# A change to a kernel

A Trainium2 kernel in Tile. Each change is traced through the code before it is run; then its result is given, and at the end why.

## The inputs

From the reference program:

~~~python
D_MODEL = 1024
BATCH = 1
SEQ = 2048
DEPTH = 2
N_A_LAYERS = DEPTH // 2
N_B_LAYERS = DEPTH - N_A_LAYERS
EPS = 1e-6
CHUNK = 128
A_WIDTH = 2 * D_MODEL
A_GROUP_WIDTH = 256
A_GROUPS = A_WIDTH // A_GROUP_WIDTH
HEAD_DIM = 128
DILATED_GROUPS = ((128, 1), (512, 4), (2048, 16))
N_GROUPS = len(DILATED_GROUPS)
Q_HEADS_PER_GROUP = D_MODEL // HEAD_DIM
KV_HEADS_PER_GROUP = 2
Q_PER_KV = Q_HEADS_PER_GROUP // KV_HEADS_PER_GROUP
N_Q_HEADS = N_GROUPS * Q_HEADS_PER_GROUP
N_KV_HEADS = N_GROUPS * KV_HEADS_PER_GROUP
B_WIDTH = Q_HEADS_PER_GROUP * HEAD_DIM
BAND = 128
kernel_name = "yoco_gmlp_dilated_hybrid"
_drawn_inputs = setup_inputs
def setup_inputs(seed: int = 0) -> dict:
    key = jax.random.key(seed)
    ks = jax.random.split(key, 24)
    nrm = lambda k, shape, sc: jax.random.normal(k, shape, jnp.float32) * sc
    D = D_MODEL
    return {
        "x": nrm(ks[0], (BATCH, SEQ, D), 1.0),
        "c": nrm(ks[1], (BATCH, D), 1.0),
        "a_ada_w": nrm(ks[2], (N_A_LAYERS, D, 3 * D), 0.5 * D ** -0.5),
        "a_ada_b": nrm(ks[3], (N_A_LAYERS, 3 * D), 0.01),
        "a_norm_g": 1.0 + nrm(ks[4], (N_A_LAYERS, D), 0.05),
        "a_w_in": nrm(ks[5], (N_A_LAYERS, D, 3 * A_WIDTH), D ** -0.5),
        "a_sgu_g": 1.0 + nrm(ks[6], (N_A_LAYERS, A_WIDTH), 0.05),
        "a_w_spatial": nrm(ks[7], (N_A_LAYERS, A_GROUPS, CHUNK, CHUNK), 0.5 * CHUNK ** -0.5),
        "a_b_spatial": 1.0 + nrm(ks[8], (N_A_LAYERS, A_GROUPS, CHUNK), 0.01),
        "a_w_out": nrm(ks[9], (N_A_LAYERS, A_WIDTH, D), A_WIDTH ** -0.5),
        "kv_ada_w": nrm(ks[10], (D, 2 * D), 0.5 * D ** -0.5),
        "kv_ada_b": nrm(ks[11], (2 * D,), 0.01),
        "kv_norm_g": 1.0 + nrm(ks[12], (D,), 0.05),
        "w_kv": nrm(ks[13], (D, 2 * N_KV_HEADS * HEAD_DIM), D ** -0.5),
        "k_norm_g": 1.0 + nrm(ks[14], (HEAD_DIM,), 0.05),
        "b_ada_w": nrm(ks[15], (N_B_LAYERS, D, 3 * D), 0.5 * D ** -0.5),
        "b_ada_b": nrm(ks[16], (N_B_LAYERS, 3 * D), 0.01),
        "b_norm_g": 1.0 + nrm(ks[17], (N_B_LAYERS, D), 0.05),
        "b_w_in": nrm(ks[18], (N_B_LAYERS, D, N_Q_HEADS * HEAD_DIM + B_WIDTH), D ** -0.5),
        "b_q_norm_g": 1.0 + nrm(ks[19], (N_B_LAYERS, HEAD_DIM), 0.05),
        "b_w_out": nrm(ks[20], (N_B_LAYERS, B_WIDTH, D), B_WIDTH ** -0.5),
    }
def setup_inputs(seed=0):
    import zlib
    import numpy as np
    out = dict(_drawn_inputs(seed))
    spreads = {}
    factors = {'a_ada_b': 8.0,
     'a_norm_g': 5.043,
     'a_sgu_g': 8.0,
     'a_b_spatial': 8.0,
     'kv_ada_b': 8.0,
     'kv_norm_g': 8.0,
     'k_norm_g': 8.0,
     'b_ada_b': 8.0,
     'b_norm_g': 8.0,
     'b_q_norm_g': 8.0}
    for name, (base, spread) in spreads.items():
        noise = np.random.default_rng([zlib.crc32(name.encode()), seed]).standard_normal(out[name].shape)
        drawn = base * np.exp(spread * noise) if base else spread * noise
        out[name] = __import__('jax').numpy.asarray(drawn.astype(out[name].dtype))
    for name, factor in factors.items():
        out[name] = (out[name] * factor).astype(out[name].dtype)
    return out
~~~

## The kernel

This version passes the check below. Parts that the changes do not touch are left out, as marked.

~~~python
from contextlib import ExitStack
import numpy as np
import concourse.bacc as bacc
import concourse.bass as bass
import concourse.tile as tile
from concourse import mybir
from concourse.bass_utils import run_bass_kernel_spmd
from concourse.masks import make_identity
from concourse._compat import with_exitstack
F32 = mybir.dt.float32
F32R = mybir.dt.float32r
AF = mybir.ActivationFunctionType
ALU = mybir.AluOpType
AX = mybir.AxisListType
P = 128
D = 1024
S = 2048
AW = 2048
NQ = 4
TPQ = 4
QT = TPQ * P
NT = S // P
KT = D // P
EPS = 1e-6
NH = 24
DIL = (1, 4, 16)
BIG = 1.0e30
@with_exitstack
def trunk(ctx, tc, out, x, c, a_ada_w, a_ada_b, a_norm_g, a_w_in, a_sgu_g, a_w_spatial,
          a_b_spatial, a_w_out, kv_ada_w, kv_ada_b, kv_norm_g, w_kv, k_norm_g, b_ada_w,
          b_ada_b, b_norm_g, b_w_in, b_q_norm_g, b_w_out, dbg=None):
    nc = tc.nc
    x = x[0]
    out = out[0]
    a_w_in = a_w_in[0]
    a_w_out = a_w_out[0]
    b_w_in = b_w_in[0]
    b_w_out = b_w_out[0]
    cp = ctx.enter_context(tc.tile_pool(name="cp", bufs=1))
    big = ctx.enter_context(tc.tile_pool(name="big", bufs=6))
    wp = ctx.enter_context(tc.tile_pool(name="wp", bufs=8))
    rp = ctx.enter_context(tc.tile_pool(name="rp", bufs=6))
    xp = ctx.enter_context(tc.tile_pool(name="xp", bufs=4))
    ep = ctx.enter_context(tc.tile_pool(name="ep", bufs=6))
    bp = ctx.enter_context(tc.tile_pool(name="bp", bufs=2))
    sp = ctx.enter_context(tc.tile_pool(name="sp", bufs=4))
    tp = ctx.enter_context(tc.tile_pool(name="tp", bufs=8))
    ap_ = ctx.enter_context(tc.tile_pool(name="ap", bufs=2))
    ps = ctx.enter_context(tc.tile_pool(name="ps", bufs=4, space=bass.MemoryType.PSUM))
    dp = ctx.enter_context(tc.tile_pool(name="dp", bufs=1, space=bass.MemoryType.DRAM))
    x1d = dp.tile([S, D], F32, name="x1d")
    kvd = dp.tile([S, 3, 512], F32, name="kvd")
    qd = [dp.tile([S, 2, 520], F32, name=f"qd{g}") for g in range(3)]
    od = [dp.tile([S, D], F32, name=f"od{g}") for g in range(3)]
    std = [dp.tile([S, 16], F32, name=f"std{g}") for g in range(3)]
    zd = dp.tile([S, D], F32, name="zd")
# ... lines 57 to 63 stand in the diff
        for _ in range(n):
            if not fillers:
                return
            g = fillers.pop(0)
            try:
                next(g)
                fillers.append(g)
            except StopIteration:
                pass
    rate = [0, 0]
    def tick(part=1.0):
        rate[1] += rate[0] * part
        n = int(rate[1])
        rate[1] -= n
        fill(n)
    def drain():
        while fillers:
            fill(1)
    def evt(name, dt=F32):
        return ep.tile([P, 512], dt, tag="ev", name=name)
    def pst(name, tag="a"):
        return ps.tile([P, 512], F32, tag=tag, name=name)
    ident = cp.tile([P, P], F32, name="ident")
    make_identity(nc, ident)
    ones = cp.tile([P, 1], F32, name="ones")
    nc.vector.memset(ones, 1.0)
    mhalf = cp.tile([P, 16], F32, name="mhalf")
    nc.vector.memset(mhalf, -0.5)
    def columns(rows, nm):
        vec = evt(f"vec{nm}")
        nc.vector.memset(vec[:, 0:P], 0.0)
        off, o = [], 0
        for r in rows:
            n = r.shape[0] // P
            nc.sync.dma_start(vec[o:o + n, 0:P], r.rearrange("(k p) -> k p", p=P))
            off.append(o)
            o += n
        pv = pst(f"pv{nm}")
        nc.tensor.transpose(pv[:, 0:P], vec[:, 0:P], ident)
        t = cp.tile([P, o], F32, name=f"cols{nm}")
        nc.vector.tensor_copy(t, pv[:, 0:o])
        return [t[:, i:i + r.shape[0] // P] for i, r in zip(off, rows)]
    def load_x(t):
        xt = xp.tile([P, D], F32, tag="xin", name=f"x_{t}")
        nc.sync.dma_start(xt, x[t * P:(t + 1) * P, :])
        return xt
    xts = [load_x(0)]
    c_c, ang_c, aab_c = columns([c[0], a_norm_g[0], a_ada_b[0, 0:2 * D]], "a")
    sc = cp.tile([P, KT], F32, name="sc")
    nc.scalar.activation(sc, c_c, AF.Silu)
    xts += [load_x(t) for t in range(1, TPQ)]
    late = {}
    def late_constants():
        kg, bg, kb, bb, sgu, kn, qn = columns(
            [kv_norm_g, b_norm_g[0], kv_ada_b, b_ada_b[0, 0:2 * D], a_sgu_g[0], k_norm_g,
             b_q_norm_g[0]], "b")
        late.update(kg=kg, bg=bg, kb=kb, bb=bb, sgu=sgu)
        gqk = cp.tile([P, 1], F32, name="gqk")
        nc.vector.tensor_scalar(gqk, kn, qn, float(P) ** -0.5, ALU.mult, ALU.mult)
        b_s = cp.tile([P, 8, P], F32, name="b_s")
        nc.sync.dma_start(b_s, a_b_spatial.rearrange("o g t -> o (g t)").broadcast_to([P, 8 * P])
                          .rearrange("p (g t) -> p g t", g=8))
        late.update(gqk=gqk, b_s=b_s)
    dist = cp.tile([P, 256], F32, name="dist")
    nc.gpsimd.iota(dist, pattern=[[1, 256]], base=-P, channel_multiplier=-1,
                   allow_small_or_imprecise_dtypes=True)
    nc.gpsimd.affine_select(dist, dist, pattern=[[-1, 256]], compare_op=ALU.is_ge,
                            fill=-BIG, base=P, channel_multiplier=1)
    nc.gpsimd.affine_select(dist, dist, pattern=[[1, 256]], compare_op=ALU.is_ge,
                            fill=-BIG, base=0, channel_multiplier=-1)
    slopes = cp.tile([P, NH], F32, name="slopes")
    for h in range(NH):
        nc.gpsimd.memset(slopes[:, h:h + 1], 2.0 ** (-8.0 * (h + 1) / NH) * DIL[h // 8])
    upto = cp.tile([P, P], F32, name="upto")
    nc.gpsimd.memset(upto, 1.0)
    nc.gpsimd.affine_select(upto, upto, pattern=[[1, P]], compare_op=ALU.is_ge, fill=0.0, base=0,
                            channel_multiplier=-1)
    def ada_acc(res, w, c0, nm):
        acc = evt(f"acc_{nm}")
        for k in range(KT):
# ... lines 144 to 159 left out
    def delayed(gen):
        for _ in gen:
            for job in later:
                job[0] -= 1
            while later and later[0][0] <= 0:
                later.pop(0)[1]()
            yield
        while later:
            yield
            later.pop(0)[1]()
    def ada_col(dst, w, c0, bo, nm):
        for h in range(2):
            res = []
            yield from ada_acc(res, w, c0 + h * 512, f"{nm}{h}")
# ... lines 174 to 178 left out
    def ada_affine(dst, w, bo, go, nm):
        yield from ada_col(dst[1], w, 0, bo[:, 0:KT], nm + "sh")
        yield from ada_col(dst[0], w, D, bo[:, KT:2 * KT], nm + "sc")
        later.append([2, lambda: nc.vector.scalar_tensor_tensor(dst[0], dst[0], 1.0, go, ALU.add, ALU.mult)])
    def ada_gate(w, b, i, nm):
        for h in range(2):
            res = []
            cs = slice(h * 512, (h + 1) * 512)
            yield from ada_acc(res, w, 2 * D + h * 512, f"{nm}{h}")
# ... lines 188 to 192 left out
            nc.sync.dma_start(gd[i:i + 1, cs], row)
# ... lines 194 to 202 left out
    def split(hi, lo, src):
        nc.scalar.activation(hi, src, AF.Copy)
        nc.vector.tensor_tensor(lo, src, hi.bitcast(F32), ALU.subtract)
    def wunits(w, k0, n0, nm, nk=KT, ordered=False):
        us = []
        for kk in range(nk):
            u = wp.tile([P, 2, 512], F32R, tag="w", name=f"w_{nm}{kk}")
            raw = rp.tile([P, 512], F32, tag="raw", name=f"raw_{nm}{kk}")
            ld = nc.sync.dma_start(raw, w[(k0 + kk) * P:(k0 + kk + 1) * P, n0:n0 + 512])
            last_ld[0] = ld
            if ordered:
                tc.keep_in_program_order(ld)
            split(u[:, 0, :], u[:, 1, :], raw)
            us.append(u)
        return us
    last_mm, last_ld = [None], [None]
    stores = []
    def store_late(n):
        for s in stores:
            s[0] += 1
        with tc.issue_after(last_ld[0].ins):
            while stores and stores[0][0] >= n:
# ... lines 225 to 228 left out
    def dense(hs, w, n0, nm, evac, early=None, ready=None):
        pts = {}
        for kh, (hh, hl) in enumerate(hs):
            us = wunits(w, kh * KT, n0, f"{nm}_{kh}_") if ready is None else ready
            if len(us) < KT:
                us = us + wunits(w, len(us), n0, f"{nm}_{kh}b_", KT - len(us))
            for pr in range(2):
# ... lines 236 to 238 left out
                for k in range(KT):
                    for t in (2 * pr, 2 * pr + 1):
                        sl = slice(t * P, (t + 1) * P)
                        mm3(pts[t], hh[:, k, sl], hl[:, k, sl], us[k],
# ... lines 243 to 248 left out
                    for t in (2 * pr, 2 * pr + 1):
                        evac(t, pts[t])
    def dense_f(hh, hl, w, n0, nm, evac):
        pts = [pst(f"pd_{nm}_{i}", "d") for i in range(2)]
        for kk in range(0, KT, 4):
            for j in range(0, 4, 2):
                u = wp.tile([P, 2, 2, 256], F32R, tag="w", name=f"w_{nm}{kk + j}")
                raw = rp.tile([P, 2, 256], F32, tag="raw", name=f"raw_{nm}{kk + j}")
                nc.sync.dma_start(
                    raw, w[(kk + j) * P:(kk + j + 2) * P, n0:n0 + 256].rearrange("(k p) n -> p k n", p=P))
                split(u[:, 0], u[:, 1], raw)
                for k in (kk + j, kk + j + 1):
                    for i in range(2):
                        wh = u[:, 0, k % 2, i * P:(i + 1) * P]
                        wl = u[:, 1, k % 2, i * P:(i + 1) * P]
                        nc.tensor.matmul(pts[i], wh, hh[:, k, :], start=k == 0, stop=False)
                        nc.tensor.matmul(pts[i], wh, hl[:, k, :], start=False, stop=False)
                        nc.tensor.matmul(pts[i], wl, hh[:, k, :], start=False, stop=k == KT - 1)
                    tick(0.25)
        for i in range(2):
            evac(i, pts[i])
    def block_of(b):
        return (b_w_in, b * D) if b < 4 else (a_w_in, AW + (b - 4) * D)
    def combine_weights(blocks, where):
        todo = [(b, k) for b in blocks for k in range(4)]
        quads = {}
        def load(i):
            b, k = todo[i]
            w, n0 = block_of(b)
            q = quads[i] = []
            for r in range(2):
                if where == "sums" or where == "both" and i % 2:
                    t = [sum_tile(f"cw{b}{k}{r}{c}")[:, 0:512] for c in range(2)]
                    for c in range(2):
                        nc.sync.dma_start(t[c], w[(4 * r + k) * P:(4 * r + k + 1) * P,
                                                  n0 + c * 512:n0 + (c + 1) * 512])
                else:
                    t = xp.tile([P, 2, 512], F32, tag="xin", name=f"cw{b}{k}{r}")
                    nc.sync.dma_start(t, w[(4 * r + k) * P:(4 * r + k + 1) * P, n0:n0 + D]
                                      .rearrange("p (c n) -> p c n", c=2))
                    t = [t[:, c, :] for c in range(2)]
                q += t
        def combine(i):
            t1, t3, t4, t2 = quads[i]
            e = nc.vector if where == "sums" else nc.gpsimd
            e.tensor_tensor(t1, t3, t1, ALU.subtract)
            e.tensor_tensor(t3, t2, t3, ALU.subtract)
            e.tensor_tensor(t2, t2, t1, ALU.subtract)
            e.tensor_tensor(t4, t4, t2, ALU.subtract)
        def store(i):
            b, k = todo[i]
            t1, t3, t4, t2 = quads.pop(i)
            for j, t in enumerate((t1, t2, t3, t4)):
                nc.sync.dma_start(wt[b][j][k * P:(k + 1) * P, :], t)
            if k == 3:
                combined.add(b)
        for i in range(len(todo) + 2):
            if 0 <= i - 2:
                store(i - 2)
            yield
            if i < len(todo):
                with tc.issue_after(last_ld[0].ins):
                    load(i)
            yield
            if 0 <= i - 1 < len(todo):
                combine(i - 1)
            yield
    combined = set()
    flip = [False]
    jobs, wo = [], {}
    def presplit():
        us, raws = {}, {}
        for i in range(2 * KT + 2):
            if i >= 2:
                nc.sync.dma_start(wod[(i - 2) // KT, (i - 2) % KT], us.pop(i - 2).bitcast(F32))
            if i < 2 * KT:
                n, kk = divmod(i, KT)
                raws[i] = rp.tile([P, 512], F32, tag="raw", name=f"rawo{n}{kk}")
                nc.sync.dma_start(raws[i], b_w_out[kk * P:(kk + 1) * P, n * 512:(n + 1) * 512])
            if 1 <= i <= 2 * KT:
                us[i - 1] = wp.tile([P, 2, 512], F32R, tag="w", name=f"wos{i - 1}")
                split(us[i - 1][:, 0, :], us[i - 1][:, 1, :], raws.pop(i - 1))
            yield
    def combine_out():
        for h in range(2):
            for k in range(4):
                q = []
                for r in range(2):
                    t = wp.tile([P, 2, 512], F32, tag="w", name=f"co{h}{k}{r}")
                    nc.sync.dma_start(t, a_w_out[(8 * h + 4 * r + k) * P:(8 * h + 4 * r + k + 1) * P, :]
                                      .rearrange("p (c n) -> p c n", c=2))
                    q += [t[:, c, :] for c in range(2)]
                yield
                yield
                t1, t3, t4, t2 = q
                for o, a, b in ((t1, t3, t1), (t3, t2, t3), (t2, t2, t1), (t4, t4, t2)):
                    nc.vector.tensor_tensor(o, a, b, ALU.subtract)
                yield
                for i, t in enumerate((t1, t2, t3, t4)):
                    u = wp.tile([P, 2, 512], F32R, tag="w", name=f"cs{h}{k}{i}")
                    split(u[:, 0, :], u[:, 1, :], t)
                    yield
                    nc.sync.dma_start(wtd[h, i, k], u.bitcast(F32))
    def y_parts(mt):
        return [{"11": m[:, 0:4, 0:256], "12": m[:, 4:8, 0:256],
                 "21": m[:, 0:4, 256:512], "22": m[:, 4:8, 256:512]} for m in mt]
    def y_op(Q, n):
        return big.tile([P, 2, 2, 4, 256], F32R, tag="big", name=f"yo{Q}{n}")
    def y_sums(f):
        nc.vector.tensor_tensor(f["21"], f["21"], f["22"], ALU.add)
        nc.vector.tensor_tensor(f["11"], f["21"], f["11"], ALU.subtract)
# ... lines 360 to 373 stand in the diff
        def product(pts, a, w, first, then, at=None, rows=()):
            for h in range(2):
                us = nxt.pop() if nxt else weights(w, h)
                if h:
                    store_late(0)
                todo = [(k, i) for k in range(4) for i in range(2)]
                if h in rows:
                    todo.sort(key=lambda ki: ki[1])
                for n, (k, i) in enumerate(todo):
                    sl = slice(i * P, (i + 1) * P)
                    mm3(pts[i], ops[a][:, h, 0, k, sl], ops[a][:, h, 1, k, sl], us[k],
                        first and h + k == 0, h == 1 and k == 3, True)
                    if n % 2 == 0:
                        continue
# ... lines 388 to 393 stand in the diff
            ops[n] = y_op(Q, n)
            for h in range(2):
                split(ops[n][:, h, 0], ops[n][:, h, 1], fs[h][src])
        def add(o, p, q):
            for i in range(2):
                nc.vector.tensor_tensor(o[i][:, 0:512], p[i], q[i][:, 0:512], ALU.add)
        def copy(pts, t):
            for i in range(2):
                nc.scalar.activation(t[i][:, 0:512], pts[i], AF.Copy)
            return t
        product(x, "11", "11", True, lambda: weights("21", 0), rows=(1,))
        u = copy(x, [sum_tile(f"ou{Q}{i}") for i in range(2)])
        operand("s4", "12")
        product(x, "12", "21", False, lambda: weights("22", 0), rows=(0, 1))
        for i in range(2):
            evac(i, 0, x[i], None)
        operand("s2", "11")
        product(y, "s4", "22", True, lambda: weights("t2", 0))
        q = copy(y, [sum_tile(f"oq{Q}{i}") for i in range(2)])
        operand("s1", "21")
        for f in fs:
            nc.vector.tensor_tensor(f["11"], f["22"], f["11"], ALU.subtract)
        operand("s3", "11")
        product(x, "s2", "t2", True, lambda: weights("t1", 0))
        add(u, x, u)
        operand("22", "22")
        product(y, "s1", "t1", True, lambda: weights("t3", 0), rows=(1,))
        w = [rp.tile([P, 512], F32, tag="raw", name=f"ow{Q}{i}") for i in range(2)]
        add(w, y, u)
        for i in range(2):
            evac(i, 1, w[i], q[i][:, 0:512])
        product(x, "s3", "t3", True, lambda: weights("t4", 0), hook)
        for i in range(2):
            evac(2 + i, 1, x[i], w[i])
        add(u, x, u)
        product(y, "22", "t4", True, after, rows=(1,))
        for i in range(2):
            evac(2 + i, 0, y[i], u[i][:, 0:512])
        return nxt.pop()
    def load_wo(n, q):
        if q % 2 == 0:
            wo[n, q // 2] = big.tile([P, 4, 2, 512], F32R, tag="big", name=f"wo{n}{q // 2}")
        h = q % 2 * 2
        nc.sync.dma_start(wo[n, q // 2][:, h:h + 2].bitcast(F32), wod[n, 2 * q:2 * q + 2].rearrange("k p t c -> p k t c"))
    def sum_tile(nm):
        return tp.tile([P, 520], F32, tag="st", name=f"st_{nm}")
    def dense_s(ops, b, nm, evac):
        x, y = ([pst(f"pd_{nm}{c}{i}", "d") for i in range(2)] for c in "ab")
        if flip[0]:
            x, y = y, x
        flip[0] = not flip[0]
        w, n0 = block_of(b)
        src = {"11": (w, 0, n0), "21": (w, 4, n0), "22": (w, 4, n0 + 512)}
        src.update({f"t{i + 1}": (wt[b][i], 0, 0) for i in range(4)})
        def product(pts, a, w, first):
            us = wunits(*src[w], f"{nm}{w}_", 4)
            store_late(5)
            hh, hl = ops[a]
            for k in range(4):
                for i in range(2):
                    sl = slice(i * P, (i + 1) * P)
                    mm3(pts[i], hh[:, k, sl], hl[:, k, sl], us[k], first and k == 0, k == 3, True)
                tick(0.2857)
            job = jobs.pop(0) if jobs else None
            if job:
                with tc.issue_after(last_ld[0].ins):
                    job()
        def tmp(n):
            return [sum_tile(f"{nm}{n}{i}") for i in range(2)]
        def add(o, p, q):
            for i in range(2):
                nc.vector.tensor_tensor(o[i][:, 0:512], p[i], q[i][:, 0:512], ALU.add)
        product(x, "11", "11", True)
        u2 = tmp("u")
        for i in range(2):
            nc.scalar.activation(u2[i][:, 0:512], x[i], AF.Copy)
        product(y, "s2", "t2", True)
        add(u2, y, u2)
        product(x, "12", "21", False)
        for i in range(2):
            evac(i, x[i], 0)
        product(y, "s3", "t3", True)
        u3 = tmp("v")
        add(u3, y, u2)
        product(x, "s1", "t1", True)
# ... lines 479 to 481 left out
        product(y, "22", "t4", False)
# ... lines 483 to 490 left out
    def dense_s2(ops, bs, nm, evac, late):
        x, y = ([pst(f"pd_{nm}{c}{i}", "d") for i in range(2)] for c in "ab")
        def product(pts, a, b, w, first):
# ... lines 494 to 496 left out
            us = wunits(*src[w], f"{nm}{b}{w}_", 4)
            store_late(5)
            hh, hl = ops[a]
            for k in range(4):
                for i in range(2):
                    sl = slice(i * P, (i + 1) * P)
                    mm3(pts[i], hh[:, k, sl], hl[:, k, sl], us[k], first and k == 0, k == 3, True)
# ... lines 504 to 521 left out
        product(y, "22", b0, "t4", True)
# ... lines 523 to 529 left out
        product(x, "s2", b0, "t2", True)
# ... lines 531 to 535 left out
        for b in bs:
            if b == b1:
                product(x, "22", b, "t4", True)
                w[b] = copy(x, "w1")
                product(y, "s2", b, "t2", True)
# ... lines 541 to 543 left out
            product(x, "s3", b, "t3", True)
# ... lines 545 to 548 left out
            product(y, "s1", b, "t1", True)
# ... lines 550 to 589 left out
    def norm_T2(xts, pr, hk, keep, nm):
# ... lines 591 to 606 left out
        for k2, pt in zip(range(0, KT, 2), pts):
            hf = keep[pr, k2] = sum_tile(f"{nm}{k2}")[:, 0:512].rearrange("p (k t) -> p k t", k=2)
# ... lines 609 to 612 left out
    def make_ops(ops, keep, nm):
# ... lines 614 to 617 left out
        for j in (0, 2):
            js = slice(j, j + 2)
            r0, r1, h0, h1 = (keep[i, j + 4 * c] for i in range(2) for c in range(2))
# ... lines 621 to 639 left out
    def spatial_weights():
        for g in range(8):
# ... lines 642 to 646 left out
            nc.gpsimd.affine_select(wst[:, g, :], wst[:, g, :], pattern=[[1, P]],
                                    compare_op=ALU.is_ge, fill=0.0, base=0, channel_multiplier=-1)
# ... lines 649 to 672 left out
    def sums_A(Q, hA, m):
# ... lines 674 to 688 left out
        def sums():
# ... lines 690 to 693 left out
            split(*ops["s2"], s["s2"])
        return ops, [sums] + [lambda n=n: split(*ops[n], s[n]) for n in ("s3", "s1", "s4")]
# ... lines 696 to 705 left out
    def begin(aff):
# ... lines 707 to 717 left out
        def load_w(c):
            ws[c] = wp.tile([P, 2, 512], F32, tag="w", name=f"wf{c}")
# ... lines 720 to 739 left out
            s4 = pst(f"pc_a{c}")
            for h in range(2):
                for i in range(2):
                    nc.tensor.matmul(s4[:, 2 * h + i:2 * h + i + 1], accs[c][:, h, i * P:(i + 1) * P],
                                     ones, start=True, stop=True)
            k2 = slice(2 * c, 2 * c + 2)
            nc.vector.tensor_tensor(aff[1][:, k2], s4[:, 0:2], aab_c[:, 2 * c:2 * c + 2], ALU.add)
            nc.vector.tensor_tensor(aff[0][:, k2], s4[:, 2:4], aab_c[:, KT + 2 * c:KT + 2 * c + 2], ALU.add)
            last = nc.vector.scalar_tensor_tensor(aff[0][:, k2], aff[0][:, k2], 1.0,
                                                  ang_c[:, 2 * c:2 * c + 2], ALU.add, ALU.mult)
            for kk in range(2):
                for pr in range(2):
                    k = 2 * c + kk
                    act = nc.scalar.activation(hf[:, k, pr * 256:pr * 256 + 256], pcs[c][pr][:, kk, :],
                                               AF.Identity, scale=aff[0][:, k:k + 1], bias=aff[1][:, k:k + 1])
            ends[:] = [last, act]
            return last
        def high(k):
            nc.scalar.activation(hA[0][:, k, :], hf[:, k, :], AF.Copy)
        def low(k):
            nc.vector.tensor_tensor(hA[1][:, k, :], hf[:, k, :], hA[0][:, k, :].bitcast(F32), ALU.subtract)
        def product(k, t):
            return nc.tensor.matmul(pts[t], hf[:, k, t * P:(t + 1) * P], ws[k // 2][:, k % 2, :],
                                    start=k == 0, stop=k == KT - 1)
        sq = sp.tile([P, 16], F32, tag="sqa", bufs=1, name="sqa0")
        rs = []
        def squares(t):
            j = wp.tile([P, D], F32, tag="w", name=f"sqj_a{t}")
            nc.scalar.activation(j, xts[t], AF.Square, accum_out=sq[:, t:t + 1])
            rs.append(rstd_of(sq[:, t:t + 1], 1, D, f"r_a{t}"))
        def scale(t):
            return nc.vector.tensor_scalar(xts[t], xts[t], rs[t][:, 0:1], None, ALU.mult)
        load_aw(0)
        load_w(0)
        for c in range(1, 4):
            load_aw(c)
            load_w(c)
        for t in range(TPQ):
            squares(t)
        for t in range(3):
            last = scale(t)
        with tc.issue_after(last.ins):
            add(0, 0)
            add(0, 1)
        with tc.issue_after(scale(3).ins):
            for k in range(2, KT):
                last = add(0, k)
        transposes(0)
        with tc.issue_after(last.ins):
            last = affine(0)
        for c in range(4):
            more = c + 1 < 4
            if more:
                transposes(c + 1)
                with tc.issue_after(last.ins):
                    if c:
                        low(2 * c - 2)
                        low(2 * c - 1)
                    for k in range(4 if c else 0, KT):
                        last = add(c + 1, k)
                if c + 2 < 4:
                    with tc.issue_after(last.ins):
                        for k in range(4):
                            last = add(c + 2, k)
            for i, (k, t) in enumerate((k, t) for k in (2 * c, 2 * c + 1) for t in range(TPQ)):
                mm = product(k, t)
                if i == 5 and more:
                    with tc.issue_after(mm.ins), tc.issue_after(last.ins):
                        last = affine(c + 1)
            high(2 * c)
            high(2 * c + 1)
        m, sqv = v_tiles(0)
        ev = v_evac(0, m, sqv, 0)
        for t in range(TPQ):
            ev(t, pts[t])
        for k in range(4, KT):
            low(k)
        return hA, m, sqv, ends
    def layer_A(Q, hA, m, sqv, j0):
        if Q:
# ... lines 820 to 826 stand in the diff
                fillers.append(ada_gate(b_ada_w[0], b_ada_b, 1, "gb"))
            if Q == 2:
                fillers.append(presplit())
        for j in range(j0, 0 if Q else 4):
            with ExitStack() as behind:
                if Q == 0 and j == 1:
                    for i in ends:
                        behind.enter_context(tc.issue_after(i.ins))
                dense([hA], a_w_in, AW + j * 512, f"v{Q}{j}", v_evac(Q, m, sqv, j))
        for t in range(TPQ):
            nc.vector.tensor_reduce(sqv[t][:, 15:16], sqv[t][:, 0:4], AX.X, ALU.add)
            rv = rstd_of(sqv[t][:, 15:16], 1, AW, f"rv{Q}_{t}")
            for h in range(2):
                nc.vector.tensor_scalar(m[h][:, t, :], m[h][:, t, :], rv[:, 0:1], None, ALU.mult)
        mt = [big.tile([P, KT, QT], F32, tag="big", name=f"mt{Q}_{h}") for h in range(2)]
        def mix(e):
            pm = pst(f"pm{Q}_{e}")
            for t in range(TPQ):
                nc.tensor.matmul(pm[:, t * P:(t + 1) * P], m[e // 8][:, t, (e % 8) * P:(e % 8 + 1) * P],
                                 wst[:, e // 2, :], start=True, stop=True)
            nc.vector.scalar_tensor_tensor(
                mt[e // 8][:, e % 8, :].rearrange("p (c t) -> p c t", t=P),
                pm.rearrange("p (c t) -> p c t", t=P), late["sgu"][:, e:e + 1],
                late["b_s"][:, e // 2, :].unsqueeze(1).broadcast_to([P, TPQ, P]), ALU.mult, ALU.add)
        for j in range(8):
            def ev(i, pt, j=j):
                e = 2 * j + i
                mix(e)
                u = evt(f"u{Q}_{e}")
                nc.scalar.activation(u, pt, AF.Gelu_apprx_tanh)
# ... lines 857 to 863 stand in the diff
        for j in range(8):
            if j % 4 == 0 and not fast:
                yT.append((bigr(f"yh{Q}{j}"), bigr(f"yl{Q}{j}")))
            def ev(i, pt, j=j):
                e = 2 * j + i
                z = evt(f"z{Q}_{e}")
                nc.scalar.activation(z, pt, AF.Silu)
                y = mt[e // 8][:, e % 8, :]
                nc.vector.tensor_tensor(y, y, z, ALU.mult)
                if fast:
                    o_ = yo["12" if e % 8 >= 4 else "11"]
                    split(o_[:, e // 8, 0, e % 4, :], o_[:, e // 8, 1, e % 4, :], y[:, 0:256])
                    if e % 8 == 7:
                        y_sums(fs[e // 8])
                    return
                yh, yl = yT[e // 8]
                nc.scalar.activation(yh[:, e % 8, :], y, AF.Copy)
                nc.vector.tensor_tensor(yl[:, e % 8, :], y, yh[:, e % 8, :].bitcast(F32), ALU.subtract)
            dense_f(*hA, a_w_in, 2 * AW + j * 256, f"z{Q}{j}", ev)
        aside[0] = True
        if Q == 0:
# ... lines 885 to 891 stand in the diff
            nc.sync.dma_start(xt, x[(Q * TPQ + t) * P:(Q * TPQ + t + 1) * P, :])
            xts.append(xt)
        sq1 = [sp.tile([P, 16], F32, tag="sq1", name=f"sq1{Q}_{t}") for t in range(TPQ)]
        hk, hb, keep = [], {}, {}
        def operands():
            hk.extend((bigr(f"hkh{Q}"), bigr(f"hkl{Q}")))
            hb.update(new_ops(f"b{Q}"))
        def done(t, n, tmp):
            s_ = slice(n * 512, (n + 1) * 512)
            nc.vector.tensor_tensor(xts[t][:, s_], xts[t][:, s_], tmp, ALU.add)
            nc.scalar.activation(tmp, xts[t][:, s_], AF.Square, accum_out=sq1[t][:, n:n + 1])
            seen[t] += 1
            if seen[t] == 2:
                tt = Q * TPQ + t
                def store():
                    nc.sync.dma_start(x1d[tt * P:(tt + 1) * P, :], xts[t])
                if fast:
                    stores.append([0, store])
                else:
                    store()
                nc.vector.tensor_tensor(sq1[t][:, 2:3], sq1[t][:, 0:1], sq1[t][:, 1:2], ALU.add)
                r = rstd_of(sq1[t][:, 2:3], 1, D, f"r_b{tt}")
                if fast and t == 0:
                    xn = big.tile([P, TPQ, D], F32, tag="big", name=f"xn{Q}")
                    xs.extend(xn[:, i, :] for i in range(TPQ))
                nc.vector.tensor_scalar(xs[t] if fast else xts[t], xts[t], r[:, 0:1], None, ALU.mult)
        xs = []
        seen = [0] * TPQ
        ahead_kv = None
        first = lambda: norm_T2((xs or xts)[0:2], 0, hk, keep, f"b{Q}_1_")
        if fast:
            gbs = [bcast(gd[0:1, n * 512:(n + 1) * 512], f"ga{Q}{n}") for n in range(2)]
            def ev(t, n, a, b):
                tmp = evt(f"xo{Q}_{n}_{t}")
                if b is not None:
                    nc.vector.tensor_tensor(tmp, a, b, ALU.add)
                nc.vector.tensor_tensor(tmp, a if b is None else tmp, gbs[n], ALU.mult)
                done(t, n, tmp)
            ahead_kv = dense_o(Q, yo, fs, ev, (4, lambda: (operands(), first())),
                               lambda: wunits(w_kv, 0, 1024, f"kv{Q}2_0_", 4))
        else:
            operands()
        for n in range(0 if fast else 2):
            gb = bcast(gd[0:1, n * 512:(n + 1) * 512], f"ga{Q}{n}")
            def ev(t, pt, n=n, gb=gb):
                tmp = evt(f"xo{Q}_{n}_{t}")
                nc.vector.tensor_tensor(tmp, pt, gb, ALU.mult)
                done(t, n, tmp)
            dense(yT, a_w_out, n * 512, f"o{Q}{n}", ev,
                  {(1, 2): first} if n else None)
        return hk, hb, keep, lambda: (norm_T2((xs or xts)[2:4], 1, hk, keep, f"b{Q}_3_"), store_late(0)), ahead_kv
    def head_norm_store(pt, nh, nm):
        w = nh * P
        sq = evt(f"hs_{nm}")
        nc.scalar.activation(sq[:, 0:w], pt[:, 0:w], AF.Square)
        s4 = sp.tile([P, 16], F32, tag="sq", name=f"s4_{nm}")
        nc.vector.tensor_reduce(s4[:, 0:nh], sq[:, 0:w].rearrange("p (h d) -> p h d", d=P),
                                AX.X, ALU.add)
        r = rstd_of(s4[:, 0:nh], nh, P, f"hr_{nm}")
        nc.vector.tensor_tensor(sq[:, 0:w].rearrange("p (h d) -> p h d", d=P),
                                pt[:, 0:w].rearrange("p (h d) -> p h d", d=P),
                                r[:, 0:nh].unsqueeze(2).broadcast_to([P, nh, P]), ALU.mult)
        return sq
    def proj_B(Q, hk, hb, keep, rest, ahead, ready):
        def rows(t):
            return slice((Q * TPQ + t) * P, (Q * TPQ + t + 1) * P)
        def kvs(t, g0, n, part):
            return kvd[rows(t), g0:g0 + n // 2, :].rearrange(
                "p g (h two d) -> p g h two d", h=2, two=2)[:, :, :, part, :]
        def ev0(t, pt):
            kt = head_norm_store(pt, 4, f"k0{Q}_{t}").rearrange("p (g h d) -> p g h d", g=2, h=2)
            for g in range(2):
                nc.sync.dma_start(kvs(t, g, 2, 0)[:, 0], kt[:, g])
        def ev1(t, pt):
            kt = head_norm_store(pt, 2, f"k1{Q}_{t}")
            nc.scalar.activation(kt[:, 256:512], pt[:, 256:512], AF.Copy)
            kt = kt.rearrange("p (g h d) -> p g h d", g=2, h=2)
            nc.sync.dma_start(kvs(t, 2, 2, 0)[:, 0], kt[:, 0])
            nc.sync.dma_start(kvs(t, 0, 2, 1)[:, 0], kt[:, 1])
        def ev2(t, pt):
# ... lines 972 to 978 left out
        def q_block(g):
            def ev(t, src, n):
# ... lines 981 to 994 left out
                stores.append([0, lambda: nc.sync.dma_start(qd[g][rows(t), n, :], src)])
# ... lines 996 to 998 left out
        def z_block(_):
            def ev(t, src, n):
                zt = evt(f"zb{n}{Q}_{t}")
                nc.scalar.activation(zt, src[:, 0:512], AF.Silu)
                nc.sync.dma_start(zd[rows(t), n * 512:(n + 1) * 512], zt)
            dense_s(hb, 3, f"z{Q}b", ev)
        ops = make_ops(hb, keep, f"b{Q}")
        rate[0] = 1.7
        kv_block(2, {(0, 1): lambda: (rest(), fillers.insert(0, ops))}, ready)
        kv_block(1)
        for _ in ops:
# ... lines 1010 to 1012 left out
        while 2 not in combined:
            fill(1)
        q_block(2)
        if Q == NQ - 1:
            fillers.append(attend([(2, b) for b in range(16)], lead=16, skew=2))
            rate[0] = 9.2
# ... lines 1019 to 1057 left out
    def att_kv(g, b):
        prev, nk, _ = geom(g, b)
        pool, tag = (wp, "w") if aside[0] else (xp, "xin")
# ... lines 1061 to 1071 left out
        _, nk, _ = geom(g, b)
# ... lines 1073 to 1098 left out
    def att_2(u):
        g, b, kh = u["id"]
        _, nk, hp = geom(g, b)
        w = nk * P
        u["pr"] = []
        for c in range(nk):
# ... lines 1105 to 1140 left out
            if u["wrap"]:
# ... lines 1142 to 1146 left out
                nc.gpsimd.affine_select(prev, prev, pattern=[[0, hp], [1, P]], compare_op=ALU.is_gt,
                                        fill=0.0, base=0, channel_multiplier=-1)
# ... lines 1149 to 1151 left out
        _, nk, hp = geom(g, b)
# ... lines 1153 to 1183 left out
        _, nk, hp = geom(g, b)
# ... lines 1185 to 1204 left out
    def attend_local(Q, wrap=False, alt=False):
        bs = range(4 * Q, 4 * Q + 4)
        yield from attend([(1, b) for b in bs], wrap, 0, 1 + (wrap or alt), wrap or alt)
# ... lines 1208 to 1211 left out
        yield from attend([(0, b) for b in bs], wrap, 3, 1 + (wrap or alt), wrap or alt)
    def attend(blocks, wrap=False, lead=0, skew=1, alt=False):
        us = [{"id": (g, b, kh), "wrap": wrap and geom(g, b)[1] == 2, "alt": alt and kh == 1}
              for g, b in blocks for kh in range(2)]
        def load(i):
            if i < len(us):
                g, b, kh = us[i]["id"]
                if kh == 0:
                    us[i]["kv"] = us[i + 1]["kv"] = att_kv(g, b)
                us[i]["qt"] = att_q(g, b, kh)
        load(0)
        for _ in range(lead):
            yield
        for i in range(len(us) + 2 + skew):
            for k, st in ((2 + skew, att_4), (1 + skew, att_3), (1, att_2), (0, att_1)):
                if 0 <= i - k < len(us):
                    if k == 0:
                        load(i + 1)
                        if i % 2:
                            us[i]["kT"] = us[i - 1]["kT"]
                    st(us[i - k])
# ... lines 1233 to 1236 left out
    def finish():
# ... lines 1238 to 1240 left out
        def weights(t0, t1):
            ts_ = slice(t0, t1)
# ... lines 1243 to 1264 left out
        def load(t):
            pool, tag = (wp, "w") if t else (xp, "xin")
# ... lines 1267 to 1286 left out
        def first():
            yield from weights(0, NT - TPQ)
# ... lines 1289 to 1293 left out
        def last():
            yield from attend_local(NQ - 1, False, True)
            yield from weights(NT - TPQ, NT)
# ... lines 1297 to 1307 left out
        rate[0] = 2.0
# ... lines 1309 to 1311 left out
        rate[0] = 5.0
# ... lines 1313 to 1346 left out
    def rest_of_ada():
        yield from ada_gate(a_ada_w[0], a_ada_b, 0, "ga")
        yield from ada_affine(affk, kv_ada_w, late["kb"], late["kg"], "k")
        yield from ada_affine(affb, b_ada_w[0], late["bb"], late["bg"], "b")
    def side_work():
        yield from delayed(rest_of_ada())
        yield from combine_weights((2, 1, 0, 3), "both")
# ... lines 1354 to 1357 left out
    rate[0] = 2.2
    for Q in range(NQ):
        if Q > 0:
            fillers.append(attend_local(Q - 1, True))
            rate[0] = 0.0
        hk, hb, keep, rest, ahead_kv = layer_A(Q, hA, m, sqv, 1 if Q == 0 else 0)
# ... lines 1364 to 1367 left out
        def ahead(Q=Q):
            if Q + 1 < NQ:
                fillers.append(make_hA(nxt, Q + 1, affa))
                rate[0] = 0.9
# ... lines 1372 to 1375 left out
        proj_B(Q, hk, hb, keep, rest, ahead, ahead_kv)
# ... lines 1377 to 1380 left out
    for _ in nxt["fin"]:
        pass
_INS = ("x", "c", "a_ada_w", "a_ada_b", "a_norm_g", "a_w_in", "a_sgu_g", "a_w_spatial",
        "a_b_spatial", "a_w_out", "kv_ada_w", "kv_ada_b", "kv_norm_g", "w_kv", "k_norm_g",
# ... lines 1385 to 1398 left out
~~~

## The check

Each version is built for the chip and then run in the instruction-level simulator with its race detector on. The run must end, and the outputs must be finite and agree with the reference within bounds. A version can fail by a data race, a semaphore race, a deadlock, NaN or inf, wrong values, a read of memory that it has not written, or a refusal by the build. The simulator fills memory that was never written with NaN and refuses most reads of bytes that still belong to an earlier tile. Tile gives a tile its slot at its first write; tiles of one tag take their slots in the order in which the code first writes them, while other ready work may be reordered; a deadlock over slots is found when the kernel is built. The race detector takes semaphore waits and drains, with what follows from them, as order. Queue order serves between TensorE's matmuls and transposes, except in the row-tile case below; on another engine it does not order a compute instruction's write after an earlier compute instruction's read, whatever the distance. It also counts as data races, when nothing orders them, two engines on one PSUM bank and 32-partition quadrant, reads included; two matmuls from different row tiles of one tiling mode into one bank and quadrant; and two Pool instructions in which different Q7 cores both read or both write the same 16 partitions, the cores being counted from each operand's start partition. A wait on an engine's compute instruction covers its earlier compute instructions. Most reads of SBUF or PSUM bytes last written under another tensor's name are refused, padding included.

## Change 1, to the kernel above

~~~diff
--- before.py
+++ after.py
@@ -57,7 +57,7 @@
     gd = dp.tile([2, D], F32, name="gd")
     wod = dp.tile([2, KT, P, 2, 512], F32, name="wod")
     hd = dp.tile([2, P, KT, 256], F32, name="hd")
-    wtd = dp.tile([2, 4, 4, P, 2, 512], F32, name="wtd")
+    wtd = dp.tile([2, 7, 4, P, 2, 512], F32, name="wtd")
     wt = [[dp.tile([512, 512], F32, name=f"wt{b}_{i}") for i in range(4)] for b in range(6)]
     fillers = []
     def fill(n):
@@ -360,14 +360,15 @@
         nc.vector.tensor_tensor(f["12"], f["12"], f["11"], ALU.subtract)
     def dense_o(Q, ops, fs, evac, hook, after):
         x, y = ([pst(f"pd_o{Q}{c}{i}", "d") for i in range(2)] for c in "ab")
+        place = {"t1": 0, "t2": 1, "t3": 2, "t4": 3, "11": 4, "21": 5, "22": 6}
         plain = {"11": (0, 0), "21": (4, 0), "22": (4, 512)}
         def weights(w, h):
-            if w in plain:
-                return wunits(a_w_out, 8 * h + plain[w][0], plain[w][1], f"o{Q}{w}{h}_", 4)
+            if Q == 1 and w in plain:
+                return wunits(a_w_out, 8 * h + plain[w][0], plain[w][1], f"o{w}{h}_", 4)
             us = []
             for k in range(4):
                 u = wp.tile([P, 2, 512], F32R, tag="w", name=f"w_o{Q}{w}{h}_{k}")
-                last_ld[0] = nc.sync.dma_start(u.bitcast(F32), wtd[h, int(w[1]) - 1, k])
+                last_ld[0] = nc.sync.dma_start(u.bitcast(F32), wtd[h, place[w], k])
                 us.append(u)
             return us
         nxt = []
@@ -388,6 +389,8 @@
                     if at and at[0] == 4 * h + n // 2:
                         with tc.issue_after(last_mm[0].ins):
                             at[1]()
+                    if Q == 1 and w in plain and (h not in rows or i):
+                        nc.sync.dma_start(wtd[h, place[w], k], us[k].bitcast(F32))
                     tick(0.2857)
             nxt.append(then())
         def operand(n, src):
@@ -820,7 +823,7 @@
             ops, sums = sums_A(Q, hA, m)
             ev = [v_evac(Q, m, sqv, j) for j in range(4)]
             dense_s2(ops, (4, 5), f"v{Q}", lambda b, t, src, n: ev[2 * (b - 4) + n](t, src[:, 0:512]), sums)
-            rate[0] = 4.1 if Q == 1 else 2.75 if Q == 2 else 2.3
+            rate[0] = 4.4 if Q == 1 else 2.75 if Q == 2 else 2.3
             if Q == 1:
                 fillers.append(combine_out())
             if Q == 1:
@@ -857,7 +860,7 @@
                 nc.vector.tensor_tensor(mt[e // 8][:, e % 8, :], mt[e // 8][:, e % 8, :], u, ALU.mult)
             dense_f(*hA, a_w_in, j * 256, f"u{Q}{j}", ev)
         yT, yo = [], {}
-        fast = Q >= 2
+        fast = Q >= 1
         fs = y_parts(mt)
         if fast:
             yo = {n: y_op(Q, n) for n in ("11", "12")}
@@ -885,7 +888,7 @@
             fillers.append(combine_weights((4, 5), "sums"))
             rate[0] = 2.2
         if Q:
-            rate[0] = 2.3 if Q == 1 else 2.3 if Q == 2 else 2.0
+            rate[0] = 2.0 if Q == 1 else 2.3 if Q == 2 else 2.0
         xts = []
         for t in range(TPQ):
             xt = xp.tile([P, D], F32, tag="xin", name=f"xr{Q}_{t}")
~~~

### Trace

1. The diff, hunk by hunk.
 - `wtd` grows in DRAM from `[2, 4, 4, P, 2, 512]` to `[2, 7, 4, P, 2, 512]`, so the second index now runs 0 to 6.
 - `dense_o` gains `place`. `weights` splits `a_w_out` only when `Q == 1 and w in plain`; every other call loads `wtd[h, place[w], k]` into tag "w".
 - `product` gains a store of `us[k]` to `wtd[h, place[w], k]`.
 - The filler rate at Q=1 goes from 4.1 to 4.4.
 - `fast` becomes `Q >= 1`, so Q=1 takes the `dense_o` path.
 - The rate behind the z loop at Q=1 goes from 2.3 to 2.0.

2. Index map. `combine_out` writes `wtd[h, i, k]` with i from 0 to 3 over `(t1, t2, t3, t4)`. `place` sends t1..t4 to 0..3, the same as the old `int(w[1]) - 1`. Slots 4, 5 and 6 belong to "11", "21" and "22". All are within 7, and no printed line other than the new store writes slots 4 to 6.

3. Does Q=1 read t-slots before `combine_out` has traced its stores? Tile orders a read only behind writes traced earlier, so trace order decides. `combine_out` makes, for each of 8 (h, k), 2 + 1 + 4 = 7 yields, hence 56 yields and a 57th call that ends it. After `rate[0] = 4.4`, 16 `dense_f` calls each make 8 ticks of 0.25, i.e. 2 units, so 32 × 4.4 = 140.8 steps.
 The fillers rotate: `attend_local(0, True)`, `combine_out` and `ada_gate`. If `ada_gate` ends near 20 steps (its yields are partly left out) and attention takes its turn each time, the 57th call falls near 57 + 57 + 20 = 134.

4. More steps come before the first t-read. `weights("t2", 0)` is called as `then()` of the "22" product, which is the third product. Each product makes 8 ticks of 0.2857 at rate 2.0, about 4.6 steps, so three add about 13.7. About 154 steps stand against about 134. The margin looks sufficient on the printed lines, though the exact attention yields are left out.

5. Can the store be issued legally? `us[k].bitcast(F32)` is a whole `[P, 2, 512]` SBUF tile, 4 bytes per element, and the destination is `[P, 2, 512]` in DRAM. It is a plain copy on the sync queue without a cast, since both sides are float32. `wtd[h, i, k]` is already written in that form by `combine_out`. The dtype and shape are legal.

6. Is the store ordered with the producer of `us[k]`? `split` writes both halves on ScalarE and VectorE before it in the trace, and the tile is read-only afterwards, so the store merely shares reads with `mm3`. The slot's release waits on all accessors, which includes this DMA. No race is seen here.

7. Does the store execute for every (h, slot, k)? Take the unsorted order first: `todo = [(k, i) for k in range(4) for i in range(2)]`. The positions are n=0 (0,0), n=1 (0,1), n=2 (1,0), n=3 (1,1), up to n=7 (3,1). `if n % 2 == 0: continue` skips the even ones. At odd n, i is 1 and `h not in rows` holds, so k = 0, 1, 2, 3 are each stored once. That covers h=0 of "11" and both halves of "22", whose call has no `rows`.

8. Now the sorted order, `todo.sort(key=lambda ki: ki[1])`, used when `h in rows`. The sort is stable, so the order is n=0 (0,0), n=1 (1,0), n=2 (2,0), n=3 (3,0), n=4 (0,1), n=5 (1,1), n=6 (2,1), n=7 (3,1). Odd n gives (1,0), (3,0), (1,1), (3,1).
 The condition `(h not in rows or i)` rejects the first two because i is 0, and accepts n=5 and n=7. So k=1 and k=3 are stored. The positions n=4 and n=6, which hold k=0 and k=2 with i=1, leave the body at `continue` before the store.

9. Which plain products use that order? `product(x, "11", "11", True, ..., rows=(1,))` uses it for h=1, and `product(x, "12", "21", False, ..., rows=(0, 1))` for both halves. Thus `wtd[1, 4, 0]`, `wtd[1, 4, 2]`, `wtd[0, 5, 0]`, `wtd[0, 5, 2]`, `wtd[1, 5, 0]` and `wtd[1, 5, 2]` are never written: six blocks of 128 × 2 × 512 floats.

10. Does anything read them? At Q=2 the test `Q == 1 and w in plain` is false, so `weights("11", 1)` runs `nc.sync.dma_start(u.bitcast(F32), wtd[h, place[w], k])` for k = 0..3, with h=1 and place 4. Its first trip k=0 reads `wtd[1, 4, 0]`, unwritten. Then `mm3(pts[i], ops[a][:, h, 0, k, sl], ..., us[k], ...)` multiplies by it into `x`, the accumulator that reaches `evac(i, 0, x[i], None)`. Q=3 does the same. The store is gated on Q == 1, so no later pass fills the gap.

11. Could a left-out line write these blocks? The full `dense_o` body stands printed, and `combine_out` is printed with its only index range 0..3. No printed line touches slots 4 and 5 elsewhere, so nothing shown closes it.

12. Remaining places. At Q=1 the `big` tiles in use follow the pattern of Q=2: hA, m and mt fill six slots of 16 KiB, and `yo` takes slots freed by `m` after the last `mix`. PSUM tag "d" still gets four tiles in `dense_o`, two each for x and y. `sum_tile` gives `dense_o` two for u, two for q and four from the hook's first `norm_T2`, against `bufs=8`, and q's two are last used before that hook. Nothing further fails on the printed lines.

13. Weighing. The filler count in steps 3 and 4 leaves a modest doubt but probably holds. The store loop of step 8 misses blocks on every schedule, because the condition is resolved in Python while tracing. Forecast: at Q=2, in the second half of the "11" product, a DMA fetches DRAM that no instruction wrote. That memory is NaN-filled in the simulator, so NaN would follow into the sums if the read itself were let through; the read of never-written memory comes first.

Verdict before the run: it reads memory that it has not written, or goes out of bounds (chance of passing: 3 in 100).

### Result

The version produced NaN or inf.

~~~text
NonfiniteError: wtd_105 has 131072 nan elements, 100%
~~~

## Trying a fix

Step 8 found it: the even-`n` `continue` precedes the store, losing k=0 and k=2. `wtd` is the tensor in `wtd_105`; 131072 = 128 × 2 × 512 is one unwritten block, 100% NaN. The store must precede that `continue` and run once per k, at i=1.

~~~diff
--- before.py
+++ after.py
@@ -385,4 +385,6 @@
                     mm3(pts[i], ops[a][:, h, 0, k, sl], ops[a][:, h, 1, k, sl], us[k],
                         first and h + k == 0, h == 1 and k == 3, True)
+                    if Q == 1 and w in plain and i:
+                        nc.sync.dma_start(wtd[h, place[w], k], us[k].bitcast(F32))
                     if n % 2 == 0:
                         continue
@@ -390,6 +392,4 @@
                         with tc.issue_after(last_mm[0].ins):
                             at[1]()
-                    if Q == 1 and w in plain and (h not in rows or i):
-                        nc.sync.dma_start(wtd[h, place[w], k], us[k].bitcast(F32))
                     tick(0.2857)
             nxt.append(then())
~~~

In both orders each k meets i=1 once, so three plain operands, two halves and four k give 24 stores, filling places 4 to 6 before Q=2 reads them. No tile is added; six more DMAs share reads of `us[k]` and delay its release. The remaining risk is `combine_out`, whose stores must precede the t-reads of their blocks: about 134 steps for all 57 calls against 154 at the first t-read, with attention's and the gate's yields partly hidden. A pass is likely. Chance of passing: 88 in 100.

The patched version passed the check.

The pass bears out the gap in the stores and shows that no late `combine_out` spoiled a t-block; the patched version was not run on a chip. It cures the fault and gives up no part of the change. That the store must run "at i=1" is too strong: a loop of stores beside `us = nxt.pop() if nxt else weights(w, h)` would serve too. The filler counts rested on left-out yields.

## Why change 1 failed

The rule comes from the code: every block of `wtd` has to be stored before a pass loads it, whatever the order of `todo`; for the plain blocks the change leaves that to Q=1. The starting kernel was protected because it read only slots 0 to 3 from `wtd` and split the plain blocks from `a_w_out` each time. A chip would be harmed: it would multiply by whatever HBM held there (not run).

The trace in hindsight. Step 8 decided it, by running the sorted order by hand; steps 9 and 10 found the blocks and the first reader. The end of step 13 and the verdict expected a report of a read of never-written memory, while the run reported NaN.

Steps 3 and 4 rested on left-out yields of `attend_local` and `ada_gate`, so the margin of about 154 against 134 is an estimate. Step 12 took the shapes of `m` and `hA` as given. The first message alone did not exclude a late `combine_out`, since its blocks have the same size; the pass of the patched version, which leaves the filler rates alone, does.

To carry over. When later reads depend on stores made in a loop under a condition, a `continue` or a work list whose order can change, enumerate the indices stored on each path and compare them with every index that is later read.
